# A change to a kernel

A Trainium2 kernel in raw Bass. Each change is traced through the code before it is run; then its result is given, and at the end why.

## The inputs

From the reference program:

~~~python
D_MODEL = 1024
BATCH = 1
SEQ = 512
DEPTH = 1
DEC_BATCH = 8
DEC_SEQ = 16
PAST_LEN = 256
CHUNK = 64
GDN_HEADS = 4
GDN_DK = 128
GDN_DV = 128
CONV_W = 4
SWA_HEADS = 8
SWA_KV_HEADS = 2
SWA_GROUP = SWA_HEADS // SWA_KV_HEADS
SWA_HD = 64
WINDOW = 128
WIN_CHUNKS = WINDOW // CHUNK
N_MEM = 256
XA_HEADS = 4
XA_HD = 128
D_FF = 4 * D_MODEL
N_BRANCH = 3
BRANCH_W = 512
DN_ALPHA = (2.0 * DEPTH) ** 0.25
DN_BETA = (8.0 * DEPTH) ** -0.25
LN_EPS = 1e-5
NORM_EPS = 1e-6
GDN_QK = GDN_HEADS * GDN_DK
GDN_V = GDN_HEADS * GDN_DV
GDN_CONV_CH = 2 * GDN_QK + GDN_V
SWA_Q = SWA_HEADS * SWA_HD
SWA_KV = SWA_KV_HEADS * SWA_HD
XA_Q = XA_HEADS * XA_HD
IN_SPLITS = (GDN_CONV_CH, GDN_HEADS, GDN_HEADS, GDN_V, SWA_Q, SWA_KV, SWA_KV, XA_Q, N_BRANCH * D_MODEL)
D_IN = sum(IN_SPLITS)
kernel_name = 'hybrid_gdn_swa_memxattn_stream_step'
~~~

The reference program's inputs, by name, type and shape:

~~~text
x_prompt: float32 [1, 512, 1024]
x_sample: float32 [8, 16, 1024]
state_gdn_s: float32 [1, 8, 4, 128, 128]
state_gdn_conv: float32 [1, 8, 3, 1536]
cache_swa_k: float32 [1, 8, 128, 2, 64]
cache_swa_v: float32 [1, 8, 128, 2, 64]
cache_mem_k: float32 [1, 8, 256, 4, 128]
cache_mem_v: float32 [1, 8, 256, 4, 128]
mem_prompt: float32 [1, 256, 1024]
w_in: float32 [1, 1024, 6408]
conv_w: float32 [1, 4, 1536]
a_log: float32 [1, 4]
dt_bias: float32 [1, 4]
gdn_norm_w: float32 [1, 128]
attn_sinks: float32 [1, 8]
w_mem_kv: float32 [1, 1024, 1024]
w_branch: float32 [1, 3, 512, 1024]
w_o: float32 [1, 1024, 1024]
ln1_g: float32 [1, 1024]
ln1_b: float32 [1, 1024]
w_up: float32 [1, 1024, 4096]
w_down: float32 [1, 4096, 1024]
ln2_g: float32 [1, 1024]
ln2_b: float32 [1, 1024]
~~~

## The kernel

This version passes the check below. Parts that the changes do not touch are left out, as marked.

~~~python
from contextlib import ExitStack
import numpy as np
import concourse.bass as bass
from concourse import mybir
F32 = mybir.dt.float32
F32R = mybir.dt.float32r
ALU = mybir.AluOpType
ACT = mybir.ActivationFunctionType
AX = mybir.AxisListType
P = 128
DM = 1024
KT = DM // P
NP = 512
NB = 8
ST = 16
TOK = NP + NB * ST
HALF = TOK // 2
TT = TOK // P
H = 4
PAD = 3
SPAN = ST + PAD
QW = NP + PAD + NB * SPAN
CW = QW - PAD
HT = 14
# ... lines 25 to 38 left out
def shape_constants():
# ... lines 40 to 53 left out
    put("nstrict_s", np.where((j < i) & same, -1.0, 0.0))
# ... lines 55 to 58 left out
    row, key = np.arange(P)[:, None] // 64, np.arange(256)[None, :] // 64
    put("win0", np.where(key <= row, 0.0, NEG))
    put("win", np.where((key <= row + 2) & (key >= row), 0.0, NEG))
    x = np.arange(240)[None, :]
    put("snew", np.where((x >= 112) & (x < 128), 0.0, NEG))
    put("tokblk", np.arange(P)[:, None] // ST == np.arange(NB)[None, :])
    return c
def level_count(stage, level, t):
    if stage in ("y", "off"):
        return (TT - 1) * (level - 4) + t
    return TT * (level - 1) + t if level < 4 else 3 * TT + (TT - 1) * (level - 4) + t
ROUNDS = [("norm", _n) for _n in range(16)] + [("gcol", 0)]
for _t in range(TT):
    ROUNDS += [(_x, _t) for _x in ("qk", "grow", "brow", "ktr", "vtr")] + ([("kk", _t - 1)] if _t else [])
ROUNDS += [("kk", TT - 1)] + [("ntr", _t) for _t in range(TT)]
for _l in range(1, 7):
    for _x in ("p", "pt", "x", "xt") if _l < 4 else ("y", "x", "xt"):
        ROUNDS += [(_x, level_count(_x, _l, _t)) for _t in range(TT if _l < 4 else TT - 1)
                   if (_x, _l) not in (("pt", 3), ("x", 6))]
for _t in range(4):
    ROUNDS += [("ks", _t), ("vn", _t), ("go", _t), ("ds", _t)]
ROUNDS += [("kst", 0), ("ks", 4), ("vn", 4), ("go", 4)] + [("ss", _n) for _n in range(8)]
ROUNDS += [("on", _n) for _n in range(8)]
ROUND = {r: _n for _n, r in enumerate(ROUNDS)}
DN_BANKS = 6
NPRE = 14
NFILL = 26 - NPRE
def fill_plan():
    steps, ends, done = {}, [], 0
    for r, (stage, n) in enumerate(ROUNDS):
        if stage == "norm":
            k = FILL_NORM
        elif stage in FILL_FIRST and n in FILL_FIRST[stage]:
# ... lines 92 to 107 stand in the diff
          o_y, o_ps, o_pconv, o_pk, o_pv, o_pm, o_ss, o_sconv, o_skT, o_svT):
    with ExitStack() as ctx:
        base = -(-nc.sbuf_base // 32) * 32
        def place(name, at, cols, dtype=F32):
            return nc.alloc_sbuf_tensor_at(name, [P, cols], dtype, offset=base + 4 * at)
        CST, SMALL, XSB, ARENA, WORK, RING = 0, 2560, 3680, 8800, 33448, 47784
        semaphores = {}
        def sem(name):
            if name not in semaphores:
                semaphores[name] = ctx.enter_context(nc.semaphore(name))
            return semaphores[name]
        cst = place("cst", CST, NCONST)
# ... lines 120 to 123 left out
        x_sb = place("x_sb", XSB, KT * TOK)
        x3 = x_sb[:, :].rearrange("p (k t) -> p k t", k=KT)
        arena = place("arena", ARENA, HT * TOK + 12 * TOK + 12 * QW)
        h_sb = arena[:, 0:HT * TOK]
        h3 = h_sb.rearrange("p (k t) -> p k t", k=HT)
        Q0 = HT * TOK
        qkv3 = arena[:, Q0:Q0 + 12 * TOK].rearrange("p (k t) -> p k t", k=12)
        P0 = Q0 + 12 * TOK
        pad3 = arena[:, P0:P0 + 12 * QW].rearrange("p (k t) -> p k t", k=12)
        work = place("work", WORK, 4 * 2560 + 4096)
        ring = place("ring", RING, 4 * 1024)
        small = place("small", SMALL, 1120)
        def word_parts(name, high, low, words):
            return tuple(place(f"{name}_{x}", at, words, F32R)[:, :] for x, at in (("high", high), ("low", low)))
# ... lines 138 to 140 left out
        fill_w = ([place("fill_w", RING + 4096, DM)[:, :]]
                  + [work[:, 10240 + DM * i:10240 + DM * (i + 1)] for i in range(3)])
        def tiles(ap):
            return ap.rearrange("p (t h x) -> p t h x", h=H, x=P)
        NT = tiles(arena[:, P0:P0 + 2560])
# ... lines 146 to 159 left out
        sq_o = [work[:, 4352 + TOK * i:4352 + TOK * (i + 1)] for i in range(2)]
        sq = [ring[:, 0:TOK], ring[:, 1024:1024 + TOK]]
        rn = [ring[:, 2048:2048 + TOK], ring[:, 3072:3072 + TOK]]
        d_sb = [heads(ring[:, 0:512]), heads(ring[:, 512:1024])]
        eg_sb = [heads(ring[:, 1024:1536]), heads(ring[:, 1536:2048])]
        KB, DEC = X, XT
        S = heads(ring[:, 3072:3584])
        r_sb = heads(ring[:, 3584:4096])
        vn_sb = d_sb[0]
        kst_sb = d_sb[1]
        vm_sb = [ring[:, 1024:2048].rearrange("p (b x) -> p b x", b=NB),
                 ring[:, 2048:3072].rearrange("p (b x) -> p b x", b=NB)]
        taken = [0]
        def sm(n, **shape):
            a = taken[0]
            taken[0] += n
            assert taken[0] <= 1120
# ... lines 177 to 189 left out
        egs = sm(32, h=H)
# ... lines 191 to 193 left out
        stats, mv, rstd, nmr = (list(x) for x in zip(*[(sm(12), sm(2), sm(1), sm(1)) for _ in range(2)]))
        psum = ctx.enter_context(nc.psum_tensor("psum", [P, 4096], F32))
        ps = [psum[:, 512 * i:512 * i + 512] for i in range(8)]
# ... lines 197 to 206 stand in the diff
        sm_sb = [a.rearrange("p (u s) -> p u s", u=2)
                 for a in (work[:, 3072:3584], work[:, 3584:4096], ring[:, 0:512])]
# ... lines 209 to 215 stand in the diff
                         for x, at in (("high", high), ("low", low)))
# ... lines 217 to 223 stand in the diff
        SLOTS = (WORK + 10240 + 3 * RAWN, WORK + 10240)
        raw = [place(f"raw{i}", at, RAWN)[:, :] for i, at in enumerate(SLOTS)]
        w_high, w_low = ([place(f"w{i}_{x}", at + d, RAWN, F32R)[:, :] for i, at in enumerate(SLOTS)]
                         for x, d in (("high", RAWN), ("low", 2 * RAWN)))
        PIECE, PIECES = 4 * P, 24
        piece_raw = [ring[:, PIECE * i:PIECE * (i + 1)] for i in (6, 1)]
        piece_parts = [word_parts(f"piece{i}", RING + (2 + 2 * i) * PIECE, RING + (3 + 2 * i) * PIECE, PIECE)
                       for i in range(2)]
# ... lines 232 to 239 stand in the diff
        hid = [parts("hid0", WORK, WORK + 5120, KT * TOK), parts("hid1", ARENA + 5120, ARENA + P0, KT * TOK)]
        relu = [arena[:, P0 + 5120 + TOK * i:P0 + 5120 + TOK * (i + 1)] for i in range(2)]
        xn = [work[:, 1024 * i:1024 * (i + 1)] for i in range(2)]
        ln2gb = work[:, 2048:4096]
        xn2 = xn + [work[:, 4096 + 1024 * i:5120 + 1024 * i] for i in range(3)]
        merged_sum = place("merged_sum", ARENA + 12 * TOK, TOK)[:, :]
# ... lines 246 to 254 left out
        def cols(ap3, c, n=TOK):
            return ap3[:, bass.ds(c * n, n)]
# ... lines 257 to 266 left out
        def wtile(w, n):
            return w[bass.ds(n, 1), :, :].rearrange("a p x -> (a p) x")
        @block.sync
        def _(sp):
            def load(dst, src, name):
                sp.dma_start(dst, src).then_inc(sem(name), 16)
            for j in range(4):
                c = slice(2 * j * TOK, 2 * (j + 1) * TOK)
                load(x_sb[:, c], xT[:, c], f"x{j}_in")
                if j < 2:
                    load(ring[:, j * 1024:(j + 1) * 1024], w_h[j], f"wa{j}_in")
            load(wab.rearrange("p k x -> p (k x)"), w_ab, "ab_in")
            for dst, src in ((dtb, dt_b.to_broadcast([P, 4])), (alog, a_log.to_broadcast([P, 4])), (nrm, norm_w),
                             (cw_sb, conv_w), (ln1c, ln1), (sinkb, sinks_row.to_broadcast([P, 8])),
                             (sinkc, sinks), (cs_in, conv_s)):
                load(dst, src, "par_in")
            def first_load(i):
                for s in range(2):
                    sp.wait_ge(sem("wa_high"), 2 * i - 1 + s)
                    sp.wait_ge(sem("wa_low"), 2 * i - 1 + s)
                    load(ring[:, s * 1024:(s + 1) * 1024], wtile(w_h, 2 * i + s), f"wa{s}_in")
            first_load(1)
            load(cst[:, :], consts, "cst_in")
            with sp.Fori(2, NPRE // 2) as i:
                first_load(i)
            def fill_load(f):
# ... lines 293 to 296 left out
                load(fill_w[f % 4], w_h[NPRE + f], f"quarter{f % 4}_in")
            for f in range(4):
                fill_load(f)
            sp.wait_ge(sem("cs_out"), 1)
            sp.dma_start(o_pconv, pad3[:, :, NP:NP + PAD]).then_inc(sem("conv_st"), 16)
            sp.dma_start(o_sconv, cs_out).then_inc(sem("conv_st"), 16)
# ... lines 303 to 308 stand in the diff
                sp.dma_start(out, h3[:, c, NP - P:NP]).then_inc(sem("out_st"), 16)
# ... lines 310 to 315 stand in the diff
                sp.wait_ge(sem("ss_out"), n + 1)
# ... lines 317 to 333 stand in the diff
                else:
                    sp.wait_ge(sem("pv_mm"), UNITS.index(("ms", 0, p - 1)) + 1)
                for e in range(2):
                    load(cm[:, e, 0, :], cmkT[2 * p + e], "cm_in")
# ... lines 338 to 352 stand in the diff
            def stream_in(n, slot, src, first=False):
                if not first:
                    sp.wait_ge(sem("high_out"), n - 1)
                    sp.wait_ge(sem("low_out"), n - 1)
                load(raw[slot][:, 0:src.shape[-1]], src, f"raw{slot}_in")
# ... lines 358 to 370 left out
            for j in range(2):
                load(ln2gb[:, j * DM:(j + 1) * DM], ln2[j:j + 1, :].to_broadcast([P, DM]), "ln2_in")
# ... lines 373 to 376 left out
            sp.wait_ge(sem("out_st"), 16 * 7)
            sp.wait_ge(sem("conv_st"), 32)
        @block.tensor
        def _(pe):
            def product3(b0, ksteps, weights, k0, act, start=True, stop=True):
                halves = [(ps[b0][:, 0:HALF], slice(0, HALF)), (ps[b0 + 1][:, 0:HALF], slice(HALF, TOK))]
                for k in range(ksteps):
                    c = slice((k0 + k) * P, (k0 + k + 1) * P)
                    for n, (weight, part) in enumerate(((0, 0), (0, 1), (1, 0))):
                        for out, half in halves:
                            mm = pe.matmul(out, weights[weight][:, c], act[part][:, k, half],
# ... lines 388 to 409 left out
                for k in range(KT):
                    mm = pe.matmul(ps[7][:, t * 8:t * 8 + 8], x3[:, k, t * P:(t + 1) * P], wab[:, k, :],
                                   start=k == 0, stop=k == KT - 1)
# ... lines 413 to 424 stand in the diff
                                pe.wait_ge(sem("fill_out"), f)
                        w = fill_w[f % 4][:, k * P:(k + 1) * P]
                        pe.matmul(ps[6][:, :], w, x3[:, k, 0:NP], start=k == 0, stop=k == KT - 1)
# ... lines 428 to 434 stand in the diff
                r = ROUND[stage, n]
                if r >= DN_BANKS:
                    old, m = ROUNDS[r - DN_BANKS]
                    pe.wait_ge(sem(f"{old}_out"), m + 1)
                return ps[r % DN_BANKS]
            def per_head(stage, t, lhsT, rhs):
                b = heads(bank(stage, t)[:, :])
                for h in range(H):
                    mm = pe.matmul(b[:, h, :], lhsT(h), rhs(h), start=True, stop=True)
                mm.then_inc(sem(f"{stage}_mm"), 1)
            def per_head_transpose(stage, t, src):
                b = heads(bank(stage, t)[:, :])
                for h in range(H):
                    mm = pe.transpose(b[:, h, :], src(h), ident)
                mm.then_inc(sem(f"{stage}_mm"), 1)
# ... lines 450 to 455 left out
            for n in range(8):
                fill_before("norm", 2 * n)
                pe.wait_ge(sem("sq_out"), n + 1)
                for j, c in enumerate((slice(0, NP), slice(NP, TOK))):
# ... lines 460 to 462 left out
            b = bank("gcol", 0)
# ... lines 464 to 470 left out
            fill_before("qk", 0)
# ... lines 472 to 492 left out
            def update(level, t):
# ... lines 494 to 499 left out
                else:
                    pe.wait_ge(sem("xt_out"), level_count("xt", level - 1, t) + 1)
# ... lines 502 to 505 left out
            for level in (1, 2, 3):
                for t in range(TT):
# ... lines 508 to 510 left out
                    else:
                        pe.wait_ge(sem("p_out"), level_count("p", level - 1, t) + 1)
                        pe.wait_ge(sem("pt_out"), level_count("pt", level - 1, t) + 1)
# ... lines 514 to 531 left out
            def new_values(t):
                fill_before("vn", t)
                pe.wait_ge(sem("r_out"), t + 1)
                per_head("vn", t, lambda h: XT[:, t, h, :], lambda h: r_sb[:, h, :])
            for t in range(TT - 1):
                fill_before("ks", t)
                pe.wait_ge(sem("xt_out"), level_count("xt", 6, t) + 1)
# ... lines 539 to 552 left out
                per_head("ds", t, lambda h: KD[:, t, h, :], lambda h: vn_sb[:, h, :])
            pe.wait_ge(sem("s0_in"), 16)
            b = heads(bank("kst", 0)[:, :])
            for h in range(H):
# ... lines 557 to 562 left out
            per_head_transpose("ks", 4, lambda h: kst_sb[:, h, :])
            pe.wait_ge(sem("xt_out"), level_count("xt", 3, 4) + 1)
# ... lines 565 to 567 left out
            b = heads(bank("go", 4)[:, :])
            pe.wait_ge(sem("vn_out"), 5)
            for h in range(H):
# ... lines 571 to 582 left out
                          start=True, stop=True).then_inc(sem("ss_mm"), 1)
            for n in range(4):
                pe.wait_ge(sem("osq_out"), n + 1)
                for j, c in enumerate((slice(0, NP), slice(NP, TOK))):
# ... lines 587 to 607 stand in the diff
                    mm = pe.transpose(b, mkv[:, st, h * P:(h + 1) * P], ident)
            mm.then_inc(sem("mkT_mm"), 1)
            def scores(n):
# ... lines 611 to 620 left out
                if kind == "ws":
                    for e in range(2):
                        j = 2 * m + e
                        for g in range(2):
                            r = slice(64 * g, 64 * g + 64)
                            q = qs_sb[r, j, :, :].rearrange("p m t -> p (m t)")
                            pe.matmul(b[r, e, 0:P], q, ck_sb[r, j, :], start=True, stop=True)
# ... lines 628 to 633 left out
                if kind == "ms":
                    pe.wait_ge(sem("cm_in"), 64 * (m + 1))
                    for e in range(2):
                        for h in range(H):
# ... lines 638 to 642 left out
            def probs_turned(n):
# ... lines 644 to 647 left out
                for u in range(2):
                    for st in range(2):
                        mm = pe.transpose(b[:, (2 * u + st) * P:(2 * u + st + 1) * P],
                                          sm_sb[n % 3][:, u, st * P:(st + 1) * P], ident)
                mm.then_inc(sem("pT_mm"), 1)
            def values(n):
                kind, t, m = UNITS[n]
                pe.wait_ge(sem("pT_out"), n + 1)
                if n >= 1:
                    pe.wait_ge(sem("at_out"), n)
                b, pT = ps[5], pT_sb[n % 2]
                for u in range(2):
# ... lines 660 to 666 stand in the diff
                            mm = pe.matmul(b[:, u * P:(u + 1) * P], mkv[:, st, c:c + P], pT[:, u, st, :], **go)
                    if kind == "ws":
                        for g in range(2):
# ... lines 670 to 676 stand in the diff
                            for st in range(2):
                                c = 512 * st + h * P
                                mm = pe.matmul(b[:, h * 32 + 16 * u:h * 32 + 16 * u + 16],
                                               cm[:, u, 1, c:c + P],
                                               pT[:, u, st, 32 * h + 16 * u:32 * h + 16 * u + 16],
                                               start=st == 0, stop=st == 1)
# ... lines 683 to 698 left out
            pe.wait_ge(sem("ck_in"), 32)
            pe.wait_ge(sem("qs_out"), 1)
            pe.wait_ge(sem("kv_out"), 4)
# ... lines 702 to 713 left out
                    pe.wait_ge(sem("high_out"), n + 1)
                    pe.wait_ge(sem("low_out"), n + 1)
# ... lines 716 to 718 left out
                        pe.wait_ge(sem("at_out"), NU)
# ... lines 720 to 732 left out
                    pe.wait_ge(sem("high_out"), n + 1)
                    pe.wait_ge(sem("low_out"), n + 1)
# ... lines 735 to 741 left out
            def to_tokens(t, done):
                if t >= 2:
                    pe.wait_ge(sem(f"{done}_norm"), t - 1)
# ... lines 745 to 747 left out
                mm.then_inc(sem(f"{done}_turn"), 1)
# ... lines 749 to 778 left out
        def _(dve):
            steps = [0]
            def then_wait(ins):
                steps[0] += 1
                ins.then_inc(sem("dve_step"), 1)
                dve.wait_ge(sem("dve_step"), steps[0])
# ... lines 785 to 851 left out
            def result(stage, n):
                dve.wait_ge(sem(f"{stage}_mm"), n + 1)
                return ps[ROUND[stage, n] % DN_BANKS]
            then_wait(dve.tensor_copy(gcl.rearrange("p t x -> p (t x)"), result("gcol", 0)[:, 0:40]))
# ... lines 856 to 860 left out
                dve.tensor_tensor(NT[:, t], heads(result("kk", t)[:, :]), DEC[:, t], ALU.mult
                                  ).then_inc(sem("kk_out"), 1)
# ... lines 863 to 870 left out
                dve.tensor_tensor(KB[:, t], qkv3[:, 4:8, t * P:(t + 1) * P], heads(result("brow", t)[:, :]),
                                  ALU.mult).then_inc(sem("brow_out"), 1)
# ... lines 873 to 909 left out
            def residual(t):
                b = heads(result("ks", t)[:, :])
                dve.tensor_tensor(r_sb, b, bc(nbeg[:, t, :], P), ALU.mult).then_inc(sem("ks_out"), 1)
                dve.wait_ge(sem("ks_out"), t + 1)
                dve.tensor_tensor(r_sb, r_sb, VB[:, t], ALU.add).then_inc(sem("r_out"), 1)
            for t in range(TT - 1):
                residual(t)
                b = heads(result("ds", t)[:, :])
# ... lines 918 to 928 left out
            for h in range(H):
# ... lines 930 to 936 left out
            stream_states(H - 1)
            for n in range(4):
                dve.wait_ge(sem("on_out"), 2 * n + 2)
                then_wait(dve.reciprocal(rn_o[n % 2], rn_o[n % 2]))
                then_wait(dve.scalar_tensor_tensor(oG[:, n, :], oG[:, n, :], nrm[:, 0:1], rn_o[n % 2],
                                                   ALU.mult, ALU.mult))
                if n == 0:
                    dve.wait_ge(sem("z_out"), 1)
# ... lines 945 to 956 stand in the diff
                                ).then_inc(sem("kv_out"), 1)
            def low_part(n, slot, width=8 * P):
                dve.wait_ge(sem("high_out"), n + 1)
                dve.tensor_tensor(w_low[slot][:, 0:width], raw[slot][:, 0:width], w_high[slot][:, 0:width],
                                  ALU.subtract).then_inc(sem("low_out"), 1)
# ... lines 962 to 1013 left out
            dve.tensor_tensor(op[2][1], oX, op[2][0], ALU.subtract).then_inc(sem("op_out"), 1)
            low_part(1, 1, RAWN)
            def merge(i, first, width=RAWN):
                total = merged_sum
                for s in range(2):
# ... lines 1019 to 1034 left out
                    else:
                        dve.wait_ge(sem("merged_two"), i + 1)
                        dve.tensor_tensor(total, total, gated[s], ALU.add).then_inc(sem("merged_out"), 1)
# ... lines 1038 to 1044 left out
            def residuals(i, n0, name, done, skip_last=False):
                for s in range(2):
# ... lines 1047 to 1059 left out
                    last.then_inc(sem(done), 1)
                    if name == "o":
                        dve.wait_ge(sem(done), 2 * i + s + 1)
# ... lines 1063 to 1066 left out
            then_wait(dve.memset(sg[0][:, 0:1], 0.0))
# ... lines 1068 to 1123 left out
        def _(act):
            steps = [0]
            def then_wait(ins):
                steps[0] += 1
                ins.then_inc(sem("act_step"), 1)
                act.wait_ge(sem("act_step"), steps[0])
            def first_high(i, s, first=False):
                act.wait_ge(sem(f"wa{s}_in"), 16 * (i + 1))
                if not first:
                    act.wait_ge(sem("h_mm"), 2 * i + (s - 1))
                act.copy(wa[s][0], ring[:, s * 1024:(s + 1) * 1024]).then_inc(sem("wa_high"), 1)
            for k in range(KT):
                if k % 2 == 0:
                    act.wait_ge(sem(f"x{k // 2}_in"), 16)
                act.copy(xa[0][:, k], x3[:, k]).then_inc(sem("xa_high"), 1)
                if k in (1, 3):
                    first_high(0, k // 2, first=True)
            def read_tile(i, dst, split):
                act.wait_ge(sem("h_mm"), 2 * i + 2)
                for d, b in halves_of(dst, 2, split):
                    last = act.copy(d, b)
                last.then_inc(sem("h_out_a"), 1)
            def silu(i, s):
                act.wait_ge(sem("conv_out"), 2 * i + (s + 1))
                row = cols(arena[:, Q0:Q0 + 12 * TOK], 2 * i + s)
# ... lines 1149 to 1160 left out
            pad_flat = arena[:, P0:P0 + 12 * QW]
# ... lines 1162 to 1168 left out
            with act.Fori(1, 6) as i:
                odd_tile(i, cols(pad_flat, 2 * i + 1, QW), True)
            odd_tile(6, h3[:, 1, :], False, weights=NPRE > 14)
            for i in range(7, NPRE // 2):
# ... lines 1173 to 1179 stand in the diff
                    act.copy(row[:, 0:NP], ps[6][:, :])
                    act.copy(row[:, NP:TOK], ps[7][:, 0:P]).then_inc(sem("fill_out"), 1)
            def lengths(stage, n, to, used):
                if n >= 2:
                    act.wait_ge(sem(used), n - 1)
                for j, c in enumerate((slice(0, NP), slice(NP, TOK))):
                    read_fills(stage, 2 * n + j)
                    act.wait_ge(sem(f"{stage}_mm"), 2 * n + j + 1)
                    b = ps[ROUND[stage, 2 * n + j] % DN_BANKS][:, 0:c.stop - c.start]
                    act.activation(to[n % 2][:, c], b, ACT.Sqrt, bias=eps[:, 0:1]).then_inc(sem(f"{stage}_out"), 1)
# ... lines 1190 to 1197 left out
            read_fills("gcol", 0)
# ... lines 1199 to 1202 left out
            for t in range(TT):
                read_fills("grow", t)
# ... lines 1205 to 1207 left out
                act.activation(eg_sb[t % 2], heads(ps[ROUND["grow", t] % DN_BANKS][:, :]), ACT.Exp
                               ).then_inc(sem("grow_out"), 1)
                act.activation(DEC[:, t], d_sb[t % 2], ACT.Exp).then_inc(sem("dec_out"), 1)
            def keep(stage, t, dst, after=None):
                read_fills(after or stage, t)
                act.wait_ge(sem(f"{after or stage}_mm"), t + 1)
                act.copy(dst, heads(ps[ROUND[stage, t] % DN_BANKS][:, :])).then_inc(sem(f"{stage}_out"), 1)
            for t in range(TT):
                keep("ntr", t, PW[:, t])
            for level in (1, 2, 3):
                for t in range(TT):
                    if level == 1:
                        act.wait_ge(sem("x0_out"), t + 1)
                    keep("p", level_count("p", level, t), PW[:, t], after="pt" if level < 3 else None)
                if level < 3:
                    for t in range(TT):
                        keep("pt", level_count("pt", level, t), PWT[:, t])
# ... lines 1225 to 1227 left out
            assert read[0] >= 16 - NPRE
            act.wait_ge(sem("h_out_v"), NPRE // 2)
            act.wait_ge(sem("h_out_a"), NPRE // 2)
            act.wait_ge(sem("fill_out"), max(16 - NPRE, 1))
            act.activation(h3[:, 0:4, :], h3[:, 0:4, :], ACT.Silu).then_inc(sem("z_out"), 1)
            for t in range(TT):
                if t == 4:
                    keep("kst", 0, kst_sb)
                keep("vn", t, vn_sb)
                keep("go", t, oG[:, :, t * P:(t + 1) * P])
# ... lines 1238 to 1243 left out
                if n >= 1:
                    lengths("on", n - 1, rn_o, "og_out")
            lengths("on", 3, rn_o, "og_out")
# ... lines 1247 to 1255 stand in the diff
                    act.wait_ge(sem("tile_mm"), n - 1)
                act.copy(w_high[slot][:, 0:width], raw[slot][:, 0:width]).then_inc(sem("high_out"), 1)
            def exponentials(n):
# ... lines 1259 to 1272 left out
            def turned(n):
# ... lines 1274 to 1276 left out
                act.copy(pT_sb[n % 2].rearrange("p u s q -> p (u s q)"), ps[4][:, :]
                         ).then_inc(sem("pT_out"), 1)
            def outputs(n):
# ... lines 1280 to 1283 left out
                if kind == "wp":
                    ins = act.copy(oS[:, m, t * P:(t + 1) * P], b[:, 0:P])
                if kind == "mp":
                    ins = act.copy(oX[:, 2 * m:2 * m + 2, t * P:(t + 1) * P],
                                   b[:, 0:256].rearrange("p (u q) -> p u q", u=2))
                if kind == "ws":
                    ins = act.copy(oS[:, :, c:c + 32].rearrange("p m (e t) -> p m e t", e=2),
# ... lines 1291 to 1293 left out
                ins.then_inc(sem("at_out"), 1)
            def piece_high(n):
                act.wait_ge(sem(f"piece{n % 2}_in"), 16 * (n // 2 + 1))
                if n >= 2:
                    act.wait_ge(sem("piece_mm"), n - 1)
                act.copy(piece_parts[n % 2][0], piece_raw[n % 2]).then_inc(sem("piece_high"), 1)
# ... lines 1300 to 1307 left out
            for n in range(NU + 3):
# ... lines 1309 to 1318 left out
                if n == last_window + 3:
                    act.wait_ge(sem("at_out"), last_window + 1)
                    act.copy(op[1][0], oS).then_inc(sem("oh_out"), 1)
                if n % 3 == 1 and n < PIECES:
                    first_gate(n // 3)
            act.wait_ge(sem("out_st"), 16 * 7)
            act.wait_ge(sem("at_out"), NU)
            act.copy(op[2][0], oX).then_inc(sem("oh_out"), 1)
            high_part(1, 1, 1, RAWN, first=True)
            def gates(i, first, width=RAWN):
# ... lines 1329 to 1340 left out
                act.copy(cols(mp_flat[0], i), merged_sum).then_inc(sem("mh_out"), 1)
# ... lines 1342 to 1351 left out
            for t in range(TT + 1):
                if t < TT:
                    deviation(t, t)
                if t >= 1:
# ... lines 1356 to 1362 left out
                    act.copy(x1[0][:, :, c], y3[:, :, c]).then_inc(sem("x1_high"), 1)
            def relus(i, n0, chunk, first=False):
                for s in range(2):
# ... lines 1366 to 1374 left out
                    act.copy(cols(hid_flat[chunk % 2][0], 2 * i + s), relu[s]).then_inc(sem("hid_high"), 1)
# ... lines 1376 to 1396 left out
        def _(pool):
            with pool.Fori(0, NPRE // 2) as i:
                for s in range(2):
                    pool.wait_ge(sem("wa_high"), 2 * i + (s + 1))
                    pool.tensor_tensor(wa[s][1], ring[:, s * 1024:(s + 1) * 1024], wa[s][0], ALU.subtract
                                       ).then_inc(sem("wa_low"), 1)
            pool.wait_ge(sem("cst_in"), 16)
            def masked(out, src, mask):
                return pool.tensor_tensor(out, src, const(mask).unsqueeze(1).to_broadcast([P, H, P]), ALU.mult)
# ... lines 1406 to 1410 left out
            for level, size in ((4, 16), (5, 32), (6, 64)):
                for t in range(TT - 1):
                    if level == 4:
                        pool.wait_ge(sem("p_mm"), level_count("p", 3, t) + 1)
                    else:
# ... lines 1416 to 1421 stand in the diff
            pool.wait_ge(sem("xo_high"), 1)
            pool.tensor_tensor(xp[1], x3, xp[0], ALU.subtract).then_inc(sem("xo_out"), 1)
            for n in range(PIECES):
# ... lines 1425 to 1431 left out
            pool.tensor_tensor(op[1][1], oS, op[1][0], ALU.subtract).then_inc(sem("xo_out"), 1)
# ... lines 1433 to 1440 left out
def kernel(x_prompt, x_sample, state_gdn_s, state_gdn_conv, cache_swa_k, cache_swa_v, cache_mem_k, cache_mem_v,
           mem_prompt, w_in, conv_w, a_log, dt_bias, gdn_norm_w, attn_sinks, w_mem_kv, w_branch, w_o,
# ... lines 1443 to 1445 left out
    def ktiles(a):
        return a.reshape(a.shape[0] // P, P, -1).transpose(1, 0, 2)
    def coltiles(a):
        k = a.shape[0] // P
        return a.reshape(k, P, -1, P).transpose(2, 1, 0, 3).reshape(-1, P, k * P)
    w_in, w_branch = np.asarray(w_in)[0], np.asarray(w_branch)[0]
    x = np.concatenate([np.asarray(x_prompt)[0], np.asarray(x_sample).reshape(NB * ST, DM)])
# ... lines 1453 to 1460 left out
    up, down = np.asarray(w_up)[0], np.asarray(w_down)[0]
    ffn = {"up": [coltiles(up[:, c * DM:(c + 1) * DM]) for c in range(4)],
           "down": [coltiles(down[c * DM:(c + 1) * DM]) for c in range(4)]}
    ck, cv = (np.asarray(c)[0].reshape(NB, P, P) for c in (cache_swa_k, cache_swa_v))
    cmk, cmv = (np.asarray(c)[0].reshape(NB, 256, H, P) for c in (cache_mem_k, cache_mem_v))
    conv_s = np.asarray(state_gdn_conv)[0].reshape(NB, PAD, 12, P)
    arrays = {
        "xT": ktiles(x.T).reshape(P, -1),
# ... lines 1469 to 1475 stand in the diff
        "w_tiles": np.concatenate([coltiles(np.asarray(w_o)[0])] + [ffn[kind][chunk] for kind, chunk in FFN_ORDER]),
        "conv_w": np.asarray(conv_w)[0].reshape(4, 12, P).transpose(2, 1, 0).reshape(P, -1),
        "conv_s": conv_s.transpose(3, 2, 0, 1).reshape(P, -1),
        "dt_b": np.asarray(dt_bias), "a_log": np.asarray(a_log),
        "norm_w": np.asarray(gdn_norm_w).reshape(P, 1),
        "sinks": np.repeat(np.asarray(attn_sinks).reshape(8), ST).reshape(P, 1),
        "sinks_row": np.asarray(attn_sinks),
        "ln1": np.concatenate([np.asarray(a).reshape(KT, P).T for a in (ln1_g, ln1_b)], axis=1),
        "ln2": np.concatenate([np.asarray(ln2_g), np.asarray(ln2_b)]),
        "s0": np.asarray(state_gdn_s)[0].transpose(2, 1, 0, 3).reshape(P, -1),
        "ckT": ck.transpose(2, 0, 1), "cvT": cv.transpose(2, 0, 1), "cv": cv.transpose(1, 0, 2),
        "cmkT": cmk.transpose(0, 3, 2, 1).reshape(NB, P, -1),
        "cmv": cmv.reshape(NB, 2, P, 512).transpose(0, 2, 1, 3).reshape(NB, P, -1),
        "consts": shape_constants(),
    }
    outs = {"o_y": (TT, P, DM), "o_ps": (P, 512), "o_pconv": (P, 12, PAD), "o_pk": (P, P), "o_pv": (P, P),
            "o_pm": (P, 2, 1024), "o_ss": (P, H * NB * P), "o_sconv": (P, 12 * NB * PAD),
            "o_skT": (P, NB, P), "o_svT": (P, NB, P)}
    nc = bacc.Bacc("TRN2", target_bir_lowering=False, num_devices=1)
    arrays = {k: np.ascontiguousarray(v) for k, v in arrays.items()}
# ... lines 1496 to 1499 left out
    y = r["o_y"].reshape(TOK, DM)
    pm = r["o_pm"].transpose(1, 0, 2).reshape(1, 1, 256, 2, H, P)
    s_kv = [r[k].transpose(1, 2, 0).reshape(1, NB, P, 2, 64) for k in ("o_skT", "o_svT")]
    return (y[:NP].reshape(1, NP, DM), y[NP:].reshape(NB, ST, DM),
            r["o_ps"].reshape(P, H, P).transpose(1, 0, 2).reshape(1, 1, H, P, P),
            r["o_pconv"].transpose(2, 1, 0).reshape(1, 1, PAD, 1536),
            r["o_pk"].T.reshape(1, 1, P, 2, 64), r["o_pv"].T.reshape(1, 1, P, 2, 64),
            pm[..., 0, :, :], pm[..., 1, :, :],
            r["o_ss"].reshape(P, H, NB, P).transpose(2, 1, 0, 3).reshape(1, NB, H, P, P),
            r["o_sconv"].reshape(P, 12, NB, PAD).transpose(2, 3, 1, 0).reshape(1, NB, PAD, 1536),
            s_kv[0], s_kv[1])
~~~

## The check

Each version is built for the chip and then run in the instruction-level simulator with its race detector on. The run must end, and the outputs must be finite and agree with the reference within bounds. A version can fail by a data race, a semaphore race, a deadlock, NaN or inf, wrong values, a read of memory that it has not written, or a refusal by the build. The simulator fills memory that was never written with NaN and refuses most reads of bytes that still belong to an earlier tile.

## Change 1, to the kernel above

~~~diff
--- before.py
+++ after.py
@@ -92,16 +92,17 @@
             k = FILL_FIRST[stage][n]
         else:
             k = FILL_EACH.get(stage, 0)
-        steps[r] = min(k, NFILL * KT - done)
+        steps[r] = min(k, NFILL * KT + 2 * KT - done)
         done += steps[r]
         while len(ends) < done // KT:
             ends.append(r)
-    assert done == NFILL * KT, done
+    assert done == (NFILL + 2) * KT, done
     return steps, ends
 FILL_NORM = 2
-FILL_EACH = {"grow": 2, "brow": 1, "ks": 2, "vn": 3, "go": 2, "ds": 1}
-FILL_FIRST = {"gcol": {0: 4}, "qk": {0: 4}, "ntr": {0: 2}, "p": {0: 2, 5: 1, 10: 1}, "x": {0: 1, 5: 1, 10: 1},
-              "y": {0: 3, 4: 3, 8: 3}}
+FILL_EACH = {"grow": 2, "brow": 1, "ks": 1, "vn": 2, "go": 1}
+FILL_FIRST = {"gcol": {0: 4}, "qk": {0: 4}, "kk": {4: 1}, "ntr": {0: 2}, "p": {0: 3, 5: 2, 10: 2},
+              "x": {0: 1, 5: 1, 10: 1}, "pt": {n: 1 for n in (1, 2, 3, 4, 6, 7, 8, 9)},
+              "xt": {0: 2, 5: 2, 10: 2, 15: 1, 19: 1}, "y": {0: 4, 4: 4, 8: 4}}
 FILL_STEPS, FILL_END = fill_plan()
 def build(nc, xT, memT, w_h, w_ab, w_mem, w_piece, w_mix, w_tiles, conv_w, conv_s, dt_b, a_log, norm_w,
           sinks, sinks_row, ln1, ln2, s0, ckT, cvT, cv, cmkT, cmv, consts,
@@ -197,10 +198,11 @@
         sc_ps = [psum[:, 1024 * i:1024 * i + 1024].rearrange("p (u s) -> p u s", u=2)[:, :, 0:256] for i in range(2)]
         W_Q, W_K, W_V, M_Q = 4, 8, 9, 10
         oG = qkv3[:, 0:4, :]
-        oS = arena[:, P0:P0 + 2560].rearrange("p (m t) -> p m t", m=H)
-        oX = arena[:, P0 + 2560:P0 + 5120].rearrange("p (m t) -> p m t", m=H)
-        vtok = arena[:, P0 + 5120:P0 + 5760].rearrange("p (t x) -> p t x", t=TT)
-        mkv = arena[:, P0 + 5760:P0 + 7808].rearrange("p (s x) -> p s x", s=2)
+        oS = arena[:, P0 + 2560:P0 + 5120].rearrange("p (m t) -> p m t", m=H)
+        oX = arena[:, P0 + 5120:P0 + 7680].rearrange("p (m t) -> p m t", m=H)
+        vtok4 = place("vtok4", RING + 5248, P)[:, :]
+        vtok = [arena[:, P0 + 2048 + P * t:P0 + 2048 + P * (t + 1)] for t in range(4)] + [vtok4]
+        mkv = arena[:, P0:P0 + 2048].rearrange("p (s x) -> p s x", s=2)
         mkT = work[:, 0:1024].rearrange("p (h s) -> p h s", h=H)
         ck_sb = work[:, 1024:2048].rearrange("p (b s) -> p b s", b=NB)
         cv_sb = work[:, 2048:3072].rearrange("p (b s) -> p b s", b=NB)
@@ -209,7 +211,8 @@
         pT_sb = [work[:, 4096 + 512 * i:4608 + 512 * i].rearrange("p (u s q) -> p u s q", u=2, s=2)
                  for i in range(2)]
         qs_sb = place("qs_sb", RING + 4096, 512)[:, :].rearrange("p (b m t) -> p b m t", b=NB, m=4)
-        mem_sb = work[:, 6144:8192].rearrange("p (k t) -> p k t", k=KT)
+        mem_sb = work[:, 0:2048].rearrange("p (k t) -> p k t", k=KT)
+        mem_w = [place("mem_w", RING + 4096, 1024)[:, 512 * i:512 * i + 512] for i in range(2)] + [work[:, 2048:2560]]
         cm = work[:, 10240:14336].rearrange("p (e w x) -> p e w x", e=2, w=2)
         def parts(name, high, low, cols):
             return tuple(place(f"{name}_{x}", at, cols, F32R)[:, :].rearrange("p (k t) -> p k t", t=TOK)
@@ -217,7 +220,7 @@
         xp = parts("x", ARENA + Q0 + 2560, XSB, KT * TOK)
         oh = place("o_high", ARENA, 12 * TOK, F32R)[:, :].rearrange("p (b k t) -> p b k t", b=3, t=TOK)
         op = [(oh[:, br], place(f"o{br}_low", at, 4 * TOK, F32R)[:, :].rearrange("p (k t) -> p k t", t=TOK))
-              for br, at in enumerate((ARENA + Q0, ARENA + P0, ARENA + P0 + 2560))]
+              for br, at in enumerate((ARENA + Q0, ARENA + P0 + 2560, ARENA + P0 + 5120))]
         mp_ = parts("merged", WORK, WORK + 5120, KT * TOK)
         RAWN = 12 * P
         JOBS, TILES = 16, 8 + 2 * FT
@@ -232,8 +235,8 @@
         gate0 = place("gate0", RING + 4608, TOK)[:, :]
         first_sum = place("first_sum", WORK + 5120, KT * TOK)[:, :]
         w_parts = list(zip(w_high, w_low))
-        sg = [arena[:, P0 + 5120 + TOK * i:P0 + 5120 + TOK * (i + 1)] for i in range(2)]
-        gated = [arena[:, P0 + 6400 + TOK * i:P0 + 6400 + TOK * (i + 1)] for i in range(2)]
+        sg = [arena[:, P0 + TOK * i:P0 + TOK * (i + 1)] for i in range(2)]
+        gated = [arena[:, P0 + TOK * (i + 2):P0 + TOK * (i + 3)] for i in range(2)]
         y_flat = arena[:, 0:KT * TOK]
         y3 = y_flat.rearrange("p (k t) -> p k t", k=KT)
         x1 = parts("x1", XSB, ARENA + Q0 + 2560, KT * TOK)
@@ -303,6 +306,14 @@
             for f in range(4, NFILL):
                 fill_load(f)
             sp.wait_ge(sem("fill_mm"), NFILL)
+            sp.wait_ge(sem("y_mm"), 12)
+            def mem_load(m):
+                if m >= 3:
+                    sp.wait_ge(sem("mem_mm"), m - 2)
+                load(mem_w[m % 3], w_mem[m], f"quarter{m % 3}_in")
+            load(mem_sb.rearrange("p k t -> p (k t)"), memT, "mem_in")
+            for m in range(3):
+                mem_load(m)
             load(S0.rearrange("p h b v -> p (h b v)"), s0, "s0_in")
             sp.wait_ge(sem("fill_out"), NFILL)
             for out, c in ((o_pk, W_K), (o_pv, W_V)):
@@ -310,6 +321,8 @@
             for out, old, c in ((o_skT, ckT, W_K), (o_svT, cvT, W_V)):
                 sp.dma_start(out[:, :, P - ST:], stream(h3[:, c, :])).then_inc(sem("out_st"), 16)
                 sp.dma_start(out[:, :, 0:P - ST], old[:, :, ST:]).then_inc(sem("out_st"), 16)
+            for m in range(3, 2 * KT):
+                mem_load(m)
             sp.wait_ge(sem("ds_out"), 4)
             sp.dma_start(o_ps, S.rearrange("p h x -> p (h x)")).then_inc(sem("ps_st"), 16)
             for n in range(8):
@@ -317,17 +330,12 @@
                 h, b = n // 2, n % 2 * 4
                 sp.dma_start(o_ss[:, (h * NB + b) * P:(h * NB + b + 4) * P],
                              S0[:, h, b:b + 4, :].rearrange("p b v -> p (b v)")).then_inc(sem("ss_st"), 16)
+            sp.wait_ge(sem("mem_mm"), 2 * KT)
             sp.wait_ge(sem("ss_mm"), 8)
-            sp.wait_ge(sem("r_out"), 5)
-            sp.wait_ge(sem("ps_st"), 16)
-            load(mem_sb.rearrange("p k t -> p (k t)"), memT, "mem_in")
-            for k in range(KT):
-                if k >= 4:
-                    sp.wait_ge(sem("mem_mm"), k - 3)
-                load(ring[:, (k % 4) * 1024:(k % 4 + 1) * 1024], w_mem[k], f"quarter{k % 4}_in")
-                if k == 3:
-                    load(ck_sb, ckT, "ck_in")
-                    load(cv_sb, cv, "ck_in")
+            load(ck_sb, ckT, "ck_in")
+            load(cv_sb, cv, "ck_in")
+            sp.wait_ge(sem("mkv_out"), 4)
+            sp.dma_start(o_pm, mkv).then_inc(sem("out_st"), 16)
             def cache_load(p):
                 if p == 0:
                     sp.wait_ge(sem("ss_st"), 16 * 8)
@@ -338,15 +346,13 @@
                     load(cm[:, e, 1, :], cmv[2 * p + e], "cm_in")
             for n in range(PIECES):
                 if n == 0:
-                    sp.wait_ge(sem("mem_mm"), KT)
+                    sp.wait_ge(sem("ps_st"), 16)
                 if n >= 2:
                     sp.wait_ge(sem("piece_high"), n - 1)
                     sp.wait_ge(sem("piece_low"), n - 1)
                 load(piece_raw[n % 2], w_piece[n], f"piece{n % 2}_in")
                 if n == 1:
                     cache_load(0)
-                    sp.wait_ge(sem("mkv_out"), 4)
-                    sp.dma_start(o_pm, mkv).then_inc(sem("out_st"), 16)
                 for p in range(1, 4):
                     if n == min(UNITS.index(("ms", 0, p - 1)) + 4, PIECES - 1):
                         cache_load(p)
@@ -413,12 +419,29 @@
             mm.then_inc(sem("ab_mm"), 1)
             with pe.Fori(1, NPRE // 2) as i:
                 h_tiles(i)
+            def memory_step(half, k):
+                m = KT * half + k
+                if m == 0:
+                    pe.wait_ge(sem("mem_in"), 16)
+                pe.wait_ge(sem(f"quarter{m % 3}_in"), 16 * (len(range(m % 3, NFILL, 4)) + m // 3 + 1))
+                if k == 0:
+                    pe.wait_ge(sem("fill_out"), NFILL)
+                    if half:
+                        pe.wait_ge(sem("mkv_out"), 2)
+                for st in range(2):
+                    mm = pe.matmul(ps[6 + st][:, :], mem_sb[:, k, st * P:(st + 1) * P], mem_w[m % 3],
+                                   start=k == 0, stop=k == KT - 1)
+                mm.then_inc(sem("mem_mm"), 1)
             filled = [0, 0]
             def fill_before(stage, n):
                 r = ROUND[stage, n]
                 while filled[1] <= r:
                     for _ in range(FILL_STEPS[filled[1]]):
                         f, k = divmod(filled[0], KT)
+                        filled[0] += 1
+                        if f >= NFILL:
+                            memory_step(f - NFILL, k)
+                            continue
                         if k == 0:
                             pe.wait_ge(sem(f"quarter{f % 4}_in"), 16 * (f // 4 + 1))
                             if f:
@@ -428,7 +451,6 @@
                         mm = pe.matmul(ps[7][:, 0:P], w, x3[:, k, NP:TOK], start=k == 0, stop=k == KT - 1)
                         if k == KT - 1:
                             mm.then_inc(sem("fill_mm"), 1)
-                        filled[0] += 1
                     filled[1] += 1
             def bank(stage, n):
                 fill_before(stage, n)
@@ -587,21 +609,12 @@
                     b = bank("on", 2 * n + j)
                     pe.matmul(b[:, 0:c.stop - c.start], const("mean"), sq_o[n % 2][:, c], start=True,
                               stop=True).then_inc(sem("on_mm"), 1)
-            pe.wait_ge(sem("on_out"), 8)
-            pe.wait_ge(sem("mem_in"), 16)
-            for k in range(KT):
-                pe.wait_ge(sem(f"quarter{k % 4}_in"), 16 * (len(range(k % 4, NFILL, 4)) + k // 4 + 1))
-                for st in range(2):
-                    for half in range(2):
-                        mm = pe.matmul(ps[2 * st + half][:, :], mem_sb[:, k, st * P:(st + 1) * P],
-                                       ring[:, (k % 4) * 1024 + half * 512:(k % 4) * 1024 + half * 512 + 512],
-                                       start=k == 0, stop=k == KT - 1)
-                mm.then_inc(sem("mem_mm"), 1)
+            pe.wait_ge(sem("mkv_out"), 4)
             for t in range(TT):
                 b = ps[6 + t // 4][:, (t % 4) * P:(t % 4 + 1) * P]
                 mm = pe.transpose(b, h3[:, W_V, tok(t)], ident)
             mm.then_inc(sem("vtok_mm"), 1)
-            pe.wait_ge(sem("mkv_out"), 4)
+            pe.wait_ge(sem("on_out"), 8)
             for h in range(H):
                 for st in range(2):
                     b = ps[4 + h // 2][:, (h % 2) * 256 + st * P:(h % 2) * 256 + st * P + P]
@@ -660,7 +673,7 @@
                     for st in range(2):
                         go = dict(start=st == 0, stop=st == 1)
                         if kind == "wp":
-                            mm = pe.matmul(b[64 * u:64 * u + 64, 0:P], vtok[:, max(t - 1, 0) + st, 64 * u:64 * u + 64],
+                            mm = pe.matmul(b[64 * u:64 * u + 64, 0:P], vtok[max(t - 1, 0) + st][:, 64 * u:64 * u + 64],
                                            pT[:, u, st, :], **go)
                         if kind == "mp":
                             c = 512 + (2 * m + u) * P
@@ -670,7 +683,7 @@
                             r = slice(64 * g, 64 * g + 64)
                             pe.matmul(b[r, u * 64:u * 64 + 64], cv_sb[:, 2 * m + u, r], pT[:, u, 0, r],
                                       start=True, stop=False)
-                            mm = pe.matmul(b[r, u * 64:u * 64 + 64], vtok[:, 4, r], pT[:, u, 1, r],
+                            mm = pe.matmul(b[r, u * 64:u * 64 + 64], vtok[4][:, r], pT[:, u, 1, r],
                                            start=False, stop=True)
                     if kind == "ms":
                         for h in range(H):
@@ -945,12 +958,9 @@
                 dve.tensor_tensor(oG[:, n, :], oG[:, n, :], h3[:, n, :], ALU.mult).then_inc(sem("og_out"), 1)
             dve.wait_ge(sem("og_out"), 4)
             dve.sem_inc(sem("gdn_end"), 1)
-            dve.wait_ge(sem("mem_mm"), KT)
-            for st in range(2):
-                dve.tensor_copy(mkv[:, st, 0:512], ps[2 * st][:, :]).then_inc(sem("mkv_out"), 1)
             dve.wait_ge(sem("vtok_mm"), 1)
-            dve.tensor_copy(vtok[:, 0:4, :].rearrange("p t x -> p (t x)"), ps[6][:, :]).then_inc(sem("kv_out"), 1)
-            dve.tensor_copy(vtok[:, 4, :], ps[7][:, 0:P]).then_inc(sem("kv_out"), 1)
+            dve.tensor_copy(arena[:, P0 + 2048:P0 + 2560], ps[6][:, :]).then_inc(sem("kv_out"), 1)
+            dve.tensor_copy(vtok4, ps[7][:, 0:P]).then_inc(sem("kv_out"), 1)
             dve.wait_ge(sem("mkT_mm"), 1)
             for j in range(2):
                 dve.tensor_copy(mkT[:, 2 * j:2 * j + 2, :].rearrange("p h s -> p (h s)"), ps[4 + j][:, :]
@@ -1173,7 +1183,15 @@
                 odd_tile(i, h3[:, 2 * (i - 6) + 1, :], False, weights=i + 1 < NPRE // 2, silus=False)
             read = [0]
             def read_fills(stage, n):
-                while read[0] < NFILL and FILL_END[read[0]] <= ROUND[stage, n]:
+                while read[0] < NFILL + 2 and FILL_END[read[0]] <= ROUND[stage, n]:
+                    if read[0] >= NFILL:
+                        half = read[0] - NFILL
+                        read[0] += 1
+                        act.wait_ge(sem("mem_mm"), KT * (half + 1))
+                        for st in range(2):
+                            act.copy(mkv[:, st, 512 * half:512 * half + 512], ps[6 + st][:, :]
+                                     ).then_inc(sem("mkv_out"), 1)
+                        continue
                     row = h3[:, NPRE - 12 + read[0], :]
                     read[0] += 1
                     act.wait_ge(sem("fill_mm"), read[0])
@@ -1247,9 +1265,6 @@
             act.copy(xp[0], x3).then_inc(sem("xo_high"), 1)
             act.wait_ge(sem("gdn_end"), 1)
             act.copy(op[0][0], oG).then_inc(sem("xo_high"), 1)
-            act.wait_ge(sem("mem_mm"), KT)
-            for st in range(2):
-                act.copy(mkv[:, st, 512:1024], ps[2 * st + 1][:, :]).then_inc(sem("mkv_out"), 1)
             def high_part(n, slot, arrived, width=8 * P, first=False):
                 act.wait_ge(sem(f"raw{slot}_in"), 16 * arrived)
                 if not first:
@@ -1416,6 +1431,7 @@
                         pool.wait_ge(sem("y_mm"), level_count("y", level - 1, t) + 1)
                     masked(PWT[:, t], NT[:, t], f"off{size}").then_inc(sem("off_out"), 1)
             pool.wait_ge(sem("fill_out"), NFILL)
+            pool.wait_ge(sem("mem_mm"), 2 * KT)
             for m in range(4):
                 last = pool.tensor_copy(qs_sb[:, :, m, :], stream(h3[:, W_Q + m, :]))
             last.then_inc(sem("qs_out"), 1)
@@ -1469,7 +1485,7 @@
         "memT": ktiles(np.asarray(mem_prompt)[0].T).reshape(P, -1),
         "w_h": coltiles(np.concatenate([w_in[:, :1536], w_z, w_qs[:, order], w_ks, w_vs, w_qx], axis=1)),
         "w_ab": ktiles(w_a).reshape(P, -1),
-        "w_mem": np.asarray(w_mem_kv)[0].reshape(KT, P, 2 * 512),
+        "w_mem": np.asarray(w_mem_kv)[0].reshape(KT, P, 2, 512).transpose(2, 0, 1, 3).reshape(2 * KT, P, 512),
         "w_piece": np.concatenate([gate[0], branch[0]], axis=2).reshape(KT, P, 3, 4 * P
                                                                         ).transpose(0, 2, 1, 3).reshape(-1, P, 4 * P),
         "w_mix": np.stack([np.concatenate([branch[b], gate[b]], axis=2) for b in (1, 2)], 1).reshape(-1, P, 12 * P),
~~~

### Trace

1. Hunks, in order.
- `fill_plan`, `FILL_*`: budget goes from `NFILL*KT` to `(NFILL+2)*KT`, with new steps at kk, pt and xt.
- Layout: `oS` to P0+2560, `oX` to P0+5120, `mkv` to P0, `vtok[0..3]` to P0+2048, `vtok4` to RING+5248, `mem_sb` to work 0:2048, `mem_w` to RING+4096 (two) and work 2048:2560. `op` lows, `sg` and `gated` follow.
- SP: memory loads come early, on `quarter0..2_in`. `ck_sb` and `o_pm` move. `ps_st` moves to the first piece.
- PE: `memory_step` in banks 6 and 7, with waits on `fill_out` and `mkv_out`. The old product is removed and `on_out` moves.
- DVE: the `mkv` copies go and the vtok targets change.
- ACT: `read_fills` copies the `mkv` halves, and the old copies go.
- Pool: gains `wait mem_mm 16`. Host: `w_mem` becomes [16,P,512].

2. Does the plan reach 112? Norm 32, gcol 36, qk 40, grow and brow 15 give 55, kk4 56, ntr0 58. Level 1: p0 61, pt1..4 65, x0 66, xt0 68. Level 2: p5 70, pt6..9 74, x5 75, xt5 77. Level 3: 79, 80, 82. Then y0 86, xt15 87, y4 91, xt19 92, y8 96. Each of t=0..3 adds ks 1, vn 2, go 1: 100, 104, 108, 112. The `min` caps t=4 at 0. The assert holds. Fills end exactly at y8, memory half 0 ends at go1, half 1 at go3.

3. Can the PE wait for a `fill_out` that ACT cannot give?
- Fill 7 starts at ntr0 and needs `fill_out` 7. Fill 6 ended at kk4. ACT's `keep("ntr",0)` calls `read_fills` before it waits for `ntr_mm`.
- Fill 8 starts at pt4. Fill 7 ended at pt3. ACT's level 1 keep of p3 uses `after="pt"`, so it reads at pt3 before waiting for `pt_mm` 4, which needs only pt3.
- Fill 9 starts at pt8. Fill 8 ended at pt7, and keep p7 reads it.
- Fill 10 starts at xt10. Fill 9 ended at x10. ACT's keeps of p10..14 do not reach x10, so the read falls to the next call, in left-out lines 1225-1227. A keep of y there would read fills before it waits, but those lines cannot be checked. Anything waiting for xt10 on ACT would be a cycle.
- Fill 11 starts inside y4, after fill 10 ends there. A keep at y4 reads before waiting.

4. The memory steps. Step 0 at ks0 waits for `mem_in` 16, `quarter0_in` 16*(3+0+1)=64 and `fill_out` 12. Fills put 3 loads on each quarter (48), so the first memory load gives 64. Even without a keep of y8, `keep("vn",0)` on ACT runs `read_fills` before waiting for `vn_mm`, so 12 arrives. SP waits for `fill_mm` 12 and `y_mm` 12, both issued before ks0.

5. Ring of three. Load m waits for `mem_mm` m-2, which is step m-3. For m=3 it waits for 1 and the step expects 80; for m=15 it waits for 13, and the step expects 16*(3+5+1)=144: quarter 0 gets m=0,3,6,9,12,15, six loads after three, 144. Each load follows the PE's full wait on the previous load of its quarter, so no count mixes two DMAs in flight, the hazard named in the Trainium skill's DMA page.

6. Does `mem_mm` cover both matmuls of a step? It is attached to st=1 only. The skill's TensorE page says matmuls complete in program order, so st=0 is covered.

7. Banks 6 and 7. Half 0 starts after `fill_out` 12, so ACT's reads of fill 11 are over. `read_fills("go",1)` waits for `mem_mm` 8 and copies banks 6 and 7, giving `mkv_out` 2. Step 8 comes at ks2 with `if half: pe.wait_ge(sem("mkv_out"), 2)`. ACT makes that copy before it waits for `go_mm` 2, and steps 0..7 precede the go1 matmul, so no cycle forms. Half 1 is copied at go3. The transposes into 6 and 7 then wait for `mkv_out` 4. DN stages use banks 0 to 5. No collision.

8. Banks 0 to 5 after the removed product. `pe.wait_ge(sem("on_out"), 8)` stands before the mkT transposes into 4 and 5, and scores come after it. Each `bank` wait covers the older rounds.

9. SP progress. S0 loads before `fill_out` 12. Loads 3..15 drain through t=3, then `ds_out` 4 is met. `mkv_out` 4 comes from go3, so `o_pm` cannot block. `out_st` is still 2+4+1=7.

10. Does `mkv` at P0 overwrite live `NT`? The last printed reads are Pool's `masked(PWT[:, t], NT[:, t], ...)` for level 6. The y products consume those through `off_out`, and ACT's write follows `mem_mm` 8, later on the PE. vtok in the last 512 columns comes later still.

11. Does work 0:2560 hold live data when `mem_sb` lands? Lines 146-159 are left out. Pool rewrites `PWT` after `y_mm` of the previous level, so `y_mm` 12 is the moment `PWT` becomes free. The wait fits `PWT` being there; the address is not printed.

12. RING+4096..5120 was `fill_w[0]`; `fill_mm` 12 orders it. `qs_sb` overlaps `mem_w[0]`, and Pool now waits for `mem_mm` 16. Pool has nothing between `fill_out` and qs that the PE needs. `gate0` covers 4608..5248, after the piece products. `vtok4` begins at 5248, so the two touch without overlap.

13. Removed waits: `r_out` 5, and `ps_st` before the ring loads. `new_values` waits for r_out before the ss products, so `ss_mm` 8 covers it. Piece 0 targets ring 3072:3584, which is `S`, and it waits for `ps_st` 16. The old ring loads also ran under ss_mm without `on_out`, writing all 4096 columns, so the "on" buffers are not in the ring. `ck_sb` waits for `mem_mm` 16, which frees `mem_sb` and `mem_w[2]`.

14. `sg` and `gated` at P0..2560 cover `mkv` and vtok. ACT waits for `out_st` 112 and `at_out` NU before `op[2][0]`, so `o_pm` and the value products are over; DVE follows through the op copies. `op[1][1]` and `op[2][1]` remain in place on `oS` and `oX`. `relu` now overlaps `op[2][1]`, but first runs in the FFN, long after the merge products.

15. Host order: `transpose(2,0,1,3)` makes index 8*half+k. Half 0 fills `mkv` columns 0:512, half 1 512:1024, as `values` expects with `c = 512 + ...`. ACT may read PSUM and write SBUF, and the fp32 operands are legal.

16. Space: the end is 47784+5376=53160 words, 212640 bytes plus `base`. The skill's 208 KiB is 212992, leaving 352 bytes. `base` is not printed. The sum fits for a small base.

17. `place("mem_w", ...)` is evaluated twice, with one name and one address. Both objects name the same bytes, so values are right. Whether the builder takes a repeated name is not shown, and the Trainium skill does not say.

18. Weighing: no printed line gives a race, cycle or wrong value. The riskiest new access is ACT's `mkv` copy from banks 6 and 7 against half 1, closed by the `mkv_out` 2 wait. What remains is a build refusal over the repeated name or the 352 bytes, then the unprinted address of `PWT`. The forecast is a pass.

Verdict before the run: it passes the check (chance of passing: 72 in 100).

### Result

The version passed the check.

## Why change 1 passed

A near version failed with a data race:

~~~text
RaceCondition: Single-core race (core 0)
WRITE(w0_low_78) without proper synchronization with prior op READ(ring_53) which is PE instruction #2608, but this WRITE is only synchronized with PE instructions through #2603.
Prior Instruction I-3180 :  PE Matmult wait:S[at_out]>=28 out=[dt.float32@psum_set+2560:[[4096, 64], [1, 128]]] in=[dt.float32@work_52_set+4096:[[14336, 128], [1, 128]], dt.float32@ring_53_set+3840:[[4096, 128], [1, 64]]] start_tensor_calc=True stop_tensor_calc=False tile_size=(128, 64) tile_position=(0, 0) 
[cut]
~~~

From that version to this one:

~~~diff
--- before.py
+++ after.py
@@ -202,5 +202,5 @@
         oX = arena[:, P0 + 5120:P0 + 7680].rearrange("p (m t) -> p m t", m=H)
         vtok4 = place("vtok4", RING + 5248, P)[:, :]
-        vtok = [ring[:, 3584 + P * t:3584 + P * (t + 1)] for t in range(4)] + [vtok4]
+        vtok = [arena[:, P0 + 2048 + P * t:P0 + 2048 + P * (t + 1)] for t in range(4)] + [vtok4]
         mkv = arena[:, P0:P0 + 2048].rearrange("p (s x) -> p s x", s=2)
         mkT = work[:, 0:1024].rearrange("p (h s) -> p h s", h=H)
@@ -960,5 +960,5 @@
             dve.sem_inc(sem("gdn_end"), 1)
             dve.wait_ge(sem("vtok_mm"), 1)
-            dve.tensor_copy(ring[:, 3584:4096], ps[6][:, :]).then_inc(sem("kv_out"), 1)
+            dve.tensor_copy(arena[:, P0 + 2048:P0 + 2560], ps[6][:, :]).then_inc(sem("kv_out"), 1)
             dve.tensor_copy(vtok4, ps[7][:, 0:P]).then_inc(sem("kv_out"), 1)
             dve.wait_ge(sem("mkT_mm"), 1)
~~~

The easy place to break is the new home of `vtok[0..3]`, which must survive until the last window values product.

The near version put them at `ring[:, 3584 + P * t:...]`. Weight slot 0 aliases that space. From the code, `SLOTS[0]` is WORK+10240+3·1536 = 48296, and `w0_low` starts 3072 words on, at 51368. That is RING+3584, so it covers ring words 3584 to 5120.

The message names PE #2608 reading `ring_53_set+3840` after `at_out>=28`. That address is `vtok[2]`, read by `values(28)` into `ps[5]`. The conflicting write is to `w0_low_78`, ordered only through #2603. The writer is likely `low_part` on slot 0: its printed wait is `high_out`, not `at_out`. The deciding rule comes from code and message: an aliased write must be ordered after the last reader.

This version uses `arena[:, P0 + 2048 + P * t:...]` and copies to the same words on DVE, outside slot 0. `vtok4` starts at RING+5248, above the slot's end at 5120. The arena words are reused by `gated[1]`, P0+1920 to P0+2560. ACT's `act.wait_ge(sem("at_out"), NU)` precedes `op[2][0]`, and DVE's `op[2][1]` reads that copy before `merge`; DVE's own wait there is left out.

On a chip. No chip run of this version is shown, and a pass in the simulator leaves that open.

The trace in hindsight. Step 14 decided the matter for the arena words, through `at_out` NU, though DVE's half rests on left-out waits. The trace did not compare `vtok4` with `w0_low`. Step 12 compared it with `gate0` only, and step 18 named the `mkv` copy as the riskiest access, while the near run shows a hazard in where vtok is placed. Recounted and right: 112 steps, 64, 80 and 144 on the quarters, 7 stores, 212640 bytes against 212992. The pass settles that the builder takes `place("mem_w", ...)` twice, that the end plus `base` is accepted, and that no race is reported for `mem_sb` over work 0:2048 (step 11). Steps 3, 10 and 11 leaned on left-out lines.

To carry over. When a buffer is moved into space shared by hand-placed aliases, compute the word range of every alias there, prefetch slots included, and find the wait that orders the next writer after the last reader.
